# A change to a kernel

A Trainium2 kernel in raw Bass. Each change is traced through the code before it is run; then its result is given, and at the end why.

## The inputs

From the reference program:

~~~python
D_MODEL = 2048
BATCH = 1
SEQ = 256
DEPTH = 1
DEC_BATCH = 8
DEC_SEQ = 4
PAST_LEN = 1024
PAGE_SIZE = 128
HEAD_DIM = 128
N_MIX_HEADS = D_MODEL // HEAD_DIM
MEM_HEADS = 4
FOX_HEADS = (N_MIX_HEADS - MEM_HEADS) // 2
HGRN_HEADS = N_MIX_HEADS - MEM_HEADS - FOX_HEADS
FOX_W = FOX_HEADS * HEAD_DIM
HGRN_W = HGRN_HEADS * HEAD_DIM
MEM_W = MEM_HEADS * HEAD_DIM
MIX_W = FOX_W + HGRN_W + MEM_W
IN_W = 3 * FOX_W + FOX_HEADS + 4 * HGRN_W + MEM_W
MEM_TOKENS = 256
Q_BLOCK = 128
HGRN_CHUNK = 64
N_GROUPS = 4
EXPERTS_PER_GROUP = 8
N_EXPERTS = N_GROUPS * EXPERTS_PER_GROUP
EXPERT_FF = D_MODEL // 4
TOP_K = 2
MOE_BLOCK = 128
EPS = 1e-6
FOX_FORGET_BIAS = 2.0
kernel_name = 'hymba_fox_hgrn2_hier_moe_step'
~~~

The reference program's inputs, by name, type and shape:

~~~text
x_prompt: float32 [1, 256, 2048]
x_sample: float32 [8, 4, 2048]
cache_fox_k: float32 [1, 80, 128, 6, 128]
cache_fox_v: float32 [1, 80, 128, 6, 128]
cache_fox_logf: float32 [1, 80, 128, 6]
cache_mem_k: float32 [1, 8, 256, 4, 128]
cache_mem_v: float32 [1, 8, 256, 4, 128]
state_hgrn: float32 [1, 8, 6, 128, 128]
page_table: int32 [8, 8]
mem_prompt: float32 [1, 256, 2048]
g_attn_norm: float32 [1, 2048]
w_in: float32 [1, 2048, 5894]
b_fox_f: float32 [1, 6]
g_fox_q: float32 [1, 128]
g_fox_k: float32 [1, 128]
lb_logits: float32 [2, 768]
g_hgrn_out: float32 [1, 128]
g_mem_norm: float32 [1, 2048]
w_mem_kv: float32 [1, 2048, 1024]
g_mem_q: float32 [1, 128]
g_mem_k: float32 [1, 128]
w_out: float32 [1, 2048, 2048]
g_ffn_norm: float32 [1, 2048]
w_router_group: float32 [1, 2048, 4]
b_router_group: float32 [1, 4]
w_router_expert: float32 [1, 2048, 32]
b_router_expert: float32 [1, 32]
w_gate_e: float32 [1, 32, 2048, 512]
w_up_e: float32 [1, 32, 2048, 512]
w_down_e: float32 [1, 32, 512, 2048]
~~~

## The kernel

This version passes the check below. Parts that the changes do not touch are left out, as marked.

~~~python
from contextlib import ExitStack
import concourse.bass as bass
from concourse import mybir
D = 2048
P = 128
KC = D // P
SEQ = 256
NB, NL = 8, 4
NS = NB * NL
T = SEQ + NS
TILES = [(0, P), (P, P), (SEQ, NS)]
MEM = 256
HF, HG, HM = 6, 6, 4
FW, MW = HF * P, HM * P
IN_W = 7 * FW + HF + MW
FF_COL = 3 * FW
NPG, PG = 8, 128
POOL = 80
PAST = NPG * PG
KEYS = PAST + NS
CH = 16
NCH = SEQ // CH
NE, NG, EPG = 32, 4, 8
FFW = 512
FB = FFW // P
EPS = 1e-6
SCALE = float(P) ** -0.5
NEG = -1.0e30
HQ, HFG, HI, HGT, FQ, FK, FV, MQ = 0, 6, 12, 18, 24, 30, 36, 42
NBLK = 46
NN = HF + HF + HM + HM + HG
SLOTS = 64
PAIRS = NE // 2
UNITS_PAIR = 12
UPP = 11
def build(nc, x_prompt, x_sample, cache_fox_k, cache_fox_v, cache_fox_logf, cache_mem_k, cache_mem_v,
# ... lines 37 to 42 left out
    ALU, ACT, AX = mybir.AluOpType, mybir.ActivationFunctionType, mybir.AxisListType
    ds = bass.ds
# ... lines 45 to 59 left out
    with ctx:
        ctx.enter_context(nc.allow_non_contiguous_dma(reason="small vectors and column blocks"))
        def sb(name, shape, dt=f32):
            return ctx.enter_context(nc.sbuf_tensor(name, shape, dt))
        def sem(name):
            return ctx.enter_context(nc.semaphore(name))
        ident = sb("ident", [P, P])
# ... lines 67 to 69 left out
        causal = sb("causal", [P, P])
        sel48 = sb("sel48", [NB * HF, NB, HF, NL])
        causal4 = sb("causal4", [NL, NB, NS])
        rep4 = sb("rep4", [NL, HF, NL])
        batch_of = sb("batch_of", [NS, NB])
        chunk_of = sb("chunk_of", [P, P // CH])
        rows = sb("rows", [65, P])
# ... lines 77 to 84 left out
        G_ATT, G_MEM, G_FFN = cols[:, 0:KC], cols[:, KC:2 * KC], cols[:, 2 * KC:3 * KC]
# ... lines 86 to 89 left out
        def view(off, *dims):
            n = 1
            for d in dims:
                n *= d
            a = arena[:, off:off + n]
            if len(dims) == 2:
                return a.rearrange("p (a b) -> p a b", b=dims[1])
            if len(dims) == 3:
                return a.rearrange("p (a b c) -> p a b c", b=dims[1], c=dims[2])
            return a
        RAW = 0
        CAT = RAW + NBLK * T
        MRAW = CAT + KC * T
        MTOK = MRAW + 8 * MEM
        TOK = MTOK + 2 * 1024
        WORK = TOK + 9 * FW
        raw = view(RAW, NBLK, T)
# ... lines 107 to 109 left out
        cat = view(CAT, KC, T)
# ... lines 111 to 113 left out
        ktok, vtok = (view(TOK + n * 3 * FW, 3, FW) for n in range(2))
# ... lines 115 to 117 left out
        WEND = WORK + KC * T + 2 * KC * 384 + KC * HF
        def heads2(n):
            return view(TOK + n * 2 * T, 2, T)
# ... lines 121 to 135 left out
        vpages = view(WORK + 4 * FW, NPG, FW)
        keysT = view(WORK + 12 * FW, HF, PAST)
        dprob = view(WORK + 12 * FW + HF * PAST, KEYS)
        mk_in = view(MRAW, 2, MW)
        mv_in = view(MRAW + 2 * MW, 2, MW)
        mkeysT = view(MRAW + 4 * MW, HM, MEM)
        mprob = view(MRAW + 4 * MW + HM * MEM, MEM)
        dprobT = view(MRAW + 4 * MW + HM * MEM + MEM, 248)
        dpT = dprobT[:, 0:192].rearrange("p (g r) -> p g r", r=24)
        mpT = dprobT[:, 192:224].rearrange("p (g r) -> p g r", r=16)
        npT = dprobT[0:NS, 224:248]
        wo_slot = [view(o, KC, 256) for o in (RAW, WORK, WORK + 4096)]
        attnT = view(WORK + 9216, 2, T)
        h_tok = view(TOK, 3, D)
        UNIT = 4096
        LATE, LATE_END = 5 * UNIT, TOK
        HSC = TOK + 3 * D
        YT = HSC + 3 * D
        UNIT5 = YT + KC * T
        FREE = UNIT5 + UNIT
        unit = [view(o, UNIT) for o in (UNIT, 2 * UNIT, UNIT5, 0, 3 * UNIT, 4 * UNIT)]
        YB = (0, 1, 6, 7)
# ... lines 158 to 169 left out
        def late(*dims):
            nonlocal LATE
            n = 1
            for d in dims:
                n *= d
            LATE += n
            assert LATE <= LATE_END
            return view(LATE - n, *dims)
# ... lines 178 to 197 left out
        HTF = [(t, c, 4) for t in range(2) for c in range(0, KC, 4)] + [(2, 0, KC)]
        HT_FILLS = len(HTF)
        def ht_out(f):
            t, c, m = HTF[f]
            return PS[:, 4 * (f % 2), :].rearrange("p (c t) -> p c t", c=m)[:, :, 0:TILES[t][1]]
        q_rows = sb("q_rows", [P, HF * 28])
        mq_rows = sb("mq_rows", [P, HM * 20])
        sel_b = sb("sel_b", [NB * HF, HF * NL])
        causal_b = view(WORK + 12 * FW + HF * PAST + KEYS, NS)[0:NL]
        nmax = sb("nmax", [P, 4])
        psum_p = sb("psum_p", [P, 4])
# ... lines 209 to 219 left out
        decay = sb("decay", [NB * HF, KEYS])
# ... lines 221 to 223 left out
        PS = ctx.enter_context(nc.psum_tensor("PS", [P, 8, 512], f32))
# ... lines 225 to 347 left out
        v_loaded = sem("v_loaded")
# ... lines 349 to 351 left out
        q_clear = sem("q_clear")
        q_set = sem("q_set")
        d_scored = sem("d_scored")
        d_max = sem("d_max")
        d_exp = sem("d_exp")
        d_rcp = sem("d_rcp")
        d_prob = sem("d_prob")
        d_t = sem("d_t")
        d_tc = sem("d_tc")
        d_pv = sem("d_pv")
        d_out = sem("d_out")
        dve_step = sem("dve_step")
        NORM = [(mem_tok_in[:, 0], P, 3), (mem_tok_in[:, 1], P, 4),
                (x_tok[:, 0], P, 0), (x_tok[:, 1], P, 1), (x_tok[:, 2], NS, 2)]
        FILLS = [(n, c, 4) for n in range(4) for c in range(0, KC, 4)] + [(4, 0, KC)]
        def fill_out(f, w):
            n, c, m = FILLS[f]
            return PS[:, f % 8, :].rearrange("p (c t) -> p c t", c=m)[:, :, 0:w]
        NORMS = [(raw[:, FQ + h, :], T, 0) for h in range(HF)] + [(raw[:, FK + h, :], T, 1) for h in range(HF)] + \
# ... lines 371 to 373 left out
        TOKF = []
# ... lines 375 to 383 left out
        NTF = len(TOKF)
        UNITS = [(True, h, qb) for h in range(HF) for qb in range(2)] + \
                [(False, h, qb) for h in range(HM) for qb in range(2)]
        NU = len(UNITS)
        def width(u):
            fox, h, qb = UNITS[u]
            return (qb + 1) * P if fox else MEM
        ORDER = [3, 4, 5, 0, 1, 2]
        LAST = [FV + h for h in range(HF)] + [MQ + h for h in range(HM)]
        block = ctx.enter_context(nc.Block())
        @block.sync
        def _(sp):
# ... lines 396 to 432 left out
            sp.dma_start(fox_logf_p[0, 0].rearrange("(a t) h -> t a h", t=P), lftok[:, 0:2, :]).then_inc(out_done, 16)
            sp.dma_start(fox_logf_s[0].rearrange("b l h -> (b l) h"), lftok[0:NS, 2, :]).then_inc(out_done, 16)
            no += 2
            sp.dma_start(ptab_row[:, :], page_table.rearrange("(a b) g -> a (b g)", a=1)).then_inc(ptrow_in, 16)
            sp.wait_ge(ptrow_in, 16)
            def load_key_page(b, g, first=False):
                page = sp.value_load(ptab_row[0:1, ds(b * NPG + g, 1)], min_val=0, max_val=POOL - 1)
                if not first:
                    sp.wait_ge(kt_filled, b * 9 + (g - 8))
                sp.dma_start(kpage[g], k_pages[ds(page, 1)].rearrange("g t n -> t (g n)")).then_inc(k_in[g], 16)
            def load_mem_keys(b, first=False):
                if not first:
                    sp.wait_ge(kt_filled, b * 9)
                sp.dma_start(mk_in, cache_mem_k[0][ds(b, 1)].rearrange("b (a t) h d -> t (b a) (h d)", t=P)).then_inc(mk_loaded, 16)
            for g in (0, 1, 2, 5, 6, 7):
                load_key_page(0, g, True)
# ... lines 449 to 456 left out
            sp.wait_ge(hn_done, NN)
            sp.dma_start(wo_slot[0], w_out_d[:, :, 0:256]).then_inc(wo_in[0], 16)
            sp.wait_ge(d_pv, NB)
            for n in (1, 2):
                sp.dma_start(wo_slot[n], w_out_d[:, :, n * 256:(n + 1) * 256]).then_inc(wo_in[n], 16)
            sp.wait_ge(out_done, 16 * no)
            for t, (t0, n) in enumerate(TILES):
# ... lines 464 to 471 left out
            def load_unit(p, u, slot):
                x, half, which = u % 2, (u // 2) % 2, u // 4
                k = (KC, KC, FB)[which] // 2
                src = (w_gate_d, w_up_d, w_down_d)[which][ds(p * 2 + x, 1), :, half * k:(half + 1) * k, :]
                sp.dma_start(unit[slot].rearrange("p (k n) -> p k n", k=k), src.rearrange("e p k n -> p (e k) n")).then_inc(unit_in[slot], 16)
            def ring_loads(p):
                for u in range(UNITS_PAIR):
                    if u < 5:
                        sp.wait_ge(units_used, p * UPP - (4 - u))
                    elif u == 5:
                        sp.wait_ge(yst_filled, p * 4)
                    else:
                        sp.wait_ge(units_used, p * UPP + (u - 5))
                    load_unit(p, u, u % 6)
# ... lines 486 to 528 left out
        def _(pool):
            n_set = 0
            def fill(ap, v):
                nonlocal n_set
                pool.memset(ap, v).then_inc(consts_set, 1)
                n_set += 1
            def pick(ap, op, value, base, pattern, cm):
                nonlocal n_set
                pool.wait_ge(consts_set, n_set)
                pool.affine_select(out=ap, in_=ap, compare_op=op, fill=value, base=base, pattern=pattern,
                                   channel_multiplier=cm).then_inc(consts_set, 1)
                n_set += 1
# ... lines 541 to 557 left out
            pick(sel48[:, :, :, :], ALU.not_equal, 1.0, 0, [[-HF, NB], [-1, HF], [0, NL]], 1)
            pick(causal4[:, :, :], ALU.is_ge, NEG, 0, [[-NL, NB], [1, NS]], 0)
            pick(causal4[:, :, :], ALU.is_ge, NEG, 0, [[NL, NB], [-1, NS]], 1)
            pick(rep4[:, :, :], ALU.not_equal, 1.0, 0, [[0, HF], [-1, NL]], 1)
            pick(batch_of[:, :], ALU.is_ge, 0.0, 0, [[-NL, NB]], 1)
            pick(batch_of[:, :], ALU.is_ge, 0.0, NL - 1, [[NL, NB]], -1)
            pick(chunk_of[:, :], ALU.is_ge, 0.0, 0, [[-CH, P // CH]], 1)
# ... lines 565 to 574 left out
            def states_out(h):
                pool.wait_ge(ds_used, 10 * h + 8)
                pool.dma_start(hgrn_state_p[0, 0, h], states[:, NCH - 1, :]).then_inc(stp_out, 16)
                pool.wait_ge(ds_used, 10 * h + 10)
                pool.dma_start(hgrn_state_s[0, :, h].rearrange("b k v -> k b v"), s_in[h % 2]).then_inc(sts_out[h % 2], 16)
                if h + 2 < HG:
                    pool.wait_ge(sts_out[h % 2], 16 * (h // 2 + 1))
                    pool.dma_start(s_in[h % 2], state_hgrn[0, :, h + 2].rearrange("b k v -> k b v")).then_inc(s_loaded[h % 2], 16)
# ... lines 583 to 598 left out
            def load_values(b, first=False):
                for g in range(NPG):
                    page = pool.value_load(ptab_row[0:1, ds(b * NPG + g, 1)], min_val=0, max_val=POOL - 1)
                    if not first:
                        pool.wait_ge(d_pv, b)
                    pool.dma_start(vpages[:, g, :], v_pages[ds(page, 1)].rearrange("g t n -> t (g n)")).then_inc(v_loaded, 16)
                if first:
                    pool.wait_ge(pa_out, NU)
                else:
                    pool.wait_ge(d_pv, b)
                pool.dma_start(mv_in, cache_mem_v[0][ds(b, 1)].rearrange("b (a t) h d -> t (b a) (h d)", t=P)).then_inc(v_loaded, 16)
# ... lines 610 to 613 left out
        def _(act):
# ... lines 615 to 647 left out
            def block_out(n):
                act.wait_ge(blk_filled, 44 + n + 1)
                act.activation(raw[:, LAST[n], :], PS[:, n % 4, 0:T], ACT.Copy).then_inc(blk_drained, 1)
# ... lines 651 to 694 left out
            for n, (dst, m, srcs) in enumerate(TOKF):
                act.wait_ge(tk_filled, n + 1)
                act.activation(dst, PS[0:m, 2 + n % 2, 0:len(srcs) * P], ACT.Copy).then_inc(tk_drained, 1)
            act.wait_ge(c_filled, 1)
            act.activation(negc[:, :], PS[0:HF, 5, 0:SEQ], ACT.Copy, scale=-1.0).then_inc(negc_set, 1)
            act.wait_ge(dec_filled, 1)
            act.activation(decay[:, :], PS[0:NB * HF, 0:3, :].rearrange("p a b -> p (a b)")[:, 0:KEYS], ACT.Copy).then_inc(decay_set, 1)
            for s in range(NU + 2):
                if s < NU:
# ... lines 704 to 706 left out
                    act.activation(probs[:, s % 2, 0:width(s)], PS[:, s % 2, 0:width(s)], ACT.Exp, bias=nmax[:, s % 2:s % 2 + 1],
                                   accum_out=psum_p[:, s % 2:s % 2 + 1]).then_inc(pa_exp, 1)
                if s >= 2:
                    fox, h, qb = UNITS[s - 2]
                    act.wait_ge(pa_pv, s - 1)
                    act.activation(cat[:, h if fox else 12 + h, qb * P:(qb + 1) * P], PS[:, 4 + s % 2, 0:P], ACT.Copy).then_inc(pa_out, 1)
            def keys_out(b, u, first=False):
                for g in range(9):
                    bank = 2 * ((u + g) % 2)
                    if g == 0 and not first:
                        act.wait_ge(d_scored, b)
                    act.wait_ge(kt_filled, b * 9 + (g + 1))
                    src = PS[:, bank, :].rearrange("p (h t) -> p h t", t=P)
                    if g < NPG:
                        act.activation(keysT[:, 0:4, g * P:(g + 1) * P], src, ACT.Copy).then_inc(kt_act, 1)
                    else:
                        act.activation(mkeysT[:, 0:2, :], PS[:, bank, :].rearrange("p (h t) -> p h t", t=MEM), ACT.Copy).then_inc(kt_act, 1)
            def decode_exp(b, first=False):
                act.wait_ge(d_max, b + 1)
                if not first:
                    act.wait_ge(d_t, b)
                act.activation(dprob[0:24, :], PS[0:24, 4:7, :].rearrange("p a b -> p (a b)")[:, 0:KEYS], ACT.Exp, bias=nmax[0:24, 2:3],
                               accum_out=psum_p[0:24, 2:3])
                act.activation(mprob[0:16, :], PS[0:16, 6, 64:64 + MEM], ACT.Exp, bias=nmax[0:16, 3:4],
                               accum_out=psum_p[0:16, 3:4]).then_inc(d_exp, 1)
            def decode_out(b):
                act.wait_ge(d_pv, b + 1)
                act.activation(cat[:, 0:HF, ds(b * NL + SEQ, NL)], PS[:, 7, 256:280].rearrange("p (h q) -> p h q", q=NL), ACT.Copy)
                act.activation(cat[:, 12:16, ds(b * NL + SEQ, NL)], PS[:, 7, 280:296].rearrange("p (h q) -> p h q", q=NL), ACT.Copy).then_inc(d_out, 1)
            keys_out(0, 0, True)
            decode_exp(0, True)
            keys_out(1, 1)
            decode_out(0)
            with act.Fori(0, 3) as i:
                for u in range(2):
                    decode_exp(i * 2 + (u + 1))
                    keys_out(i * 2 + (u + 2), u)
                    decode_out(i * 2 + (u + 1))
            decode_exp(NB - 1)
            decode_out(NB - 1)
            for n in range(KC):
                act.wait_ge(wo_filled, n + 1)
                if n >= 2:
                    act.wait_ge(at_filled, n - 1)
                act.activation(attnT[:, n % 2, :], PS[:, n % 2, 0:T], ACT.Copy).then_inc(wo_drained, 1)
            act.wait_ge(h_added, 3 * KC)
            for t, (t0, n) in enumerate(TILES):
                if t:
                    act.wait_ge(h_ssq, t)
                act.activation(h_scaled[0:n, t, :], h_tok[0:n, t, :], ACT.Square, accum_out=ssq[0:n, 5 + t:6 + t]).then_inc(h_ssq, 1)
            act.wait_ge(h_ssq, 3)
            for t, (t0, n) in enumerate(TILES):
                act.activation(rstd[0:n, 5 + t:6 + t], ssq[0:n, 5 + t:6 + t], ACT.Sqrt, bias=eps_t[0:n, :], scale=1.0 / D).then_inc(h_sqrt, 1)
            for n, (o, i) in enumerate(((rw[:, :, 0:NG], rw[:, :, 0:NG]), (rw[:, :, 60:61], rw[:, :, 60:61]))):
                act.wait_ge(rt_sub, n + 1)
                act.activation(o, i, ACT.Exp).then_inc(rt_exp, 1)
            def pair_act(p):
                act.wait_ge(units_used, p * UPP + 4)
                act.activation(hS[:, :], PS[:, 0, :], ACT.Silu).then_inc(pair_silu, 1)
                act.wait_ge(ph_filled, p + 1)
                act.activation(hT.rearrange("p k s -> p (k s)"), PS[:, 6, :], ACT.Copy).then_inc(pair_hT, 1)
                act.wait_ge(g_filled, p + 1)
                act.activation(gate_slot[:, :], PS[:, 7, 0:T], ACT.Copy).then_inc(g_copied, 1)
                for n in (0, 2):
                    act.wait_ge(yst_filled, p * 4 + (n + 1))
                    act.activation(yslot[:, n * 512:(n + 1) * 512], PS[:, YB[n], :], ACT.Copy).then_inc(yst_act, 1)
            act.wait_ge(h_out, 48)
            with act.Fori(0, PAIRS) as p:
# ... lines 775 to 786 left out
        def _(dve):
            steps = [0]
            def step(ins):
                steps[0] += 1
                ins.then_inc(dve_step, 1)
                dve.wait_ge(dve_step, steps[0])
# ... lines 793 to 804 left out
            def drain(f):
                n, c, m = FILLS[f]
                w = NORM[n][1]
                dst, g = (memT, G_MEM) if n < 2 else (xT, G_ATT)
                t0 = (n if n < 2 else n - 2) * P
                dve.wait_ge(tT_filled, f + 1)
                dve.tensor_tensor(dst[:, c:c + m, t0:t0 + w], fill_out(f, w),
                                  g[:, c:c + m].rearrange("p (c a) -> p c a", a=1).to_broadcast([P, m, w]),
                                  ALU.mult).then_inc(tT_drained, 1)
# ... lines 814 to 839 left out
            def pr(a):
                return a[:, :, 0:SEQ].rearrange("p h (n t) -> p h n t", t=CH)
            def sa(a):
                return a[:, :, SEQ:T].rearrange("p h (n t) -> p h n t", t=NL)
            def packed(buf, j):
                return buf.rearrange("p h t -> p (h t)")[:, 0:2 * NCH * (CH - j)].rearrange("p (h n t) -> p h n t", h=2, n=NCH)
            S_OFF = [0, 64, 112, 144]
            def spacked(a, j):
                return a[:, S_OFF[j]:S_OFF[j] + 16 * (NL - j)].rearrange("p (h n t) -> p h n t", h=2, n=NB)
            with dve.Fori(0, 3) as g:
                n_step = 0
                def gstep(ins):
                    nonlocal n_step
                    n_step += 1
                    ins.then_inc(hg_step, 1)
                    dve.wait_ge(hg_step, g * G_STEPS + n_step)
# ... lines 856 to 863 left out
                def add_distance(j):
                    dve.wait_ge(intra_filled, g * 17 + (j + 1))
                    o = gO if j == 0 else gTmp
                    dve.tensor_tensor(pr(o)[:, :, :, j:CH], packed(PS[:, 6 + j % 2, :].rearrange("p (h t) -> p h t", h=2), j),
                                      pr(gV)[:, :, :, 0:CH - j], ALU.mult).then_inc(intra_used, 1)
                    dve.wait_ge(intra_used, g * 17 + (j + 2))
                    if j:
                        gstep(dve.tensor_tensor(pr(gO)[:, :, :, j:CH], pr(gO)[:, :, :, j:CH], pr(gTmp)[:, :, :, j:CH], ALU.add))
# ... lines 872 to 915 left out
            def ststep(ins):
                nonlocal n_st
                n_st += 1
                ins.then_inc(st_step, 1)
                dve.wait_ge(st_step, n_st)
            def add_inter(h):
                dve.wait_ge(oi_filled, h + 1)
                o = cat[:, 6 + h, CH:T]
                dve.tensor_tensor(o, o, PS[:, 7, CH:T], ALU.add).then_inc(o_added, 1)
# ... lines 925 to 969 left out
            step(dve.tensor_copy(lftok[:, 0:2, :], PS[:, 4, 0:2 * HF].rearrange("p (t h) -> p t h", h=HF)))
            dve.tensor_copy(lftok[0:NS, 2, :], PS[0:NS, 4, 2 * HF:3 * HF]).then_inc(lft_drained, 1)
            dve.wait_ge(lft_drained, 1)
            dve.tensor_tensor(lfm[:, :, :], lftok[0:NS, 2:3, :].to_broadcast([NS, NB, HF]),
                              batch_of[:, :].rearrange("p (b a) -> p b a", a=1).to_broadcast([NS, NB, HF]),
                              ALU.mult).then_inc(lfm_done, 1)
            for s in range(NU + 2):
# ... lines 977 to 989 left out
                if s < NU:
                    dve.wait_ge(pa_scored, s + 1)
                    if s >= 2:
                        dve.wait_ge(pa_exp, s - 1)
                    dve.tensor_reduce(nmax[:, s % 2:s % 2 + 1], PS[:, s % 2, 0:width(s)], AX.X, ALU.max, negate=True).then_inc(pa_max, 1)
            dve.memset(q_rows[:, :], 0.0).then_inc(q_clear, 1)
            dve.memset(mq_rows[:, :], 0.0).then_inc(q_clear, 1)
            dve.wait_ge(q_clear, 2)
            def queries(b, first=False):
                if not first:
                    dve.wait_ge(d_scored, b)
                q = ds(b * NL + SEQ, NL)
                dve.tensor_copy(q_rows[:, :].rearrange("p (h c) -> p h c", c=28)[:, :, 0:NL], raw[:, FQ:FQ + HF, q])
                dve.tensor_copy(mq_rows[:, :].rearrange("p (h c) -> p h c", c=20)[:, :, 0:NL], raw[:, MQ:MQ + HM, q])
                dve.tensor_copy(causal_b.rearrange("p (a k) -> p a k", a=1), causal4[:, ds(b, 1), :])
                dve.tensor_copy(sel_b[:, :].rearrange("p (a h q) -> p a h q", a=1, q=NL), sel48[:, ds(b, 1), :, :]).then_inc(q_set, 1)
            def keys_out(b, u, gs):
                for g in gs:
                    bank = 2 * ((u + g) % 2) + 1
                    dve.wait_ge(kt_filled, b * 9 + (g + 1))
                    if g < NPG:
                        dve.tensor_copy(keysT[:, 4:6, g * P:(g + 1) * P],
                                        PS[:, bank, 0:2 * P].rearrange("p (h t) -> p h t", t=P)).then_inc(kt_dve, 1)
                    else:
                        dve.tensor_copy(mkeysT[:, 2:4, :], PS[:, bank, :].rearrange("p (h t) -> p h t", t=MEM)).then_inc(kt_dve, 1)
            def decode_max(b):
                dve.wait_ge(d_scored, b + 1)
                dve.tensor_reduce(nmax[0:24, 2:3], PS[0:24, 4:7, :].rearrange("p a b -> p (a b)")[:, 0:KEYS], AX.X, ALU.max, negate=True)
                dve.tensor_reduce(nmax[0:16, 3:4], PS[0:16, 6, 64:64 + MEM], AX.X, ALU.max, negate=True).then_inc(d_max, 1)
            def decode_norm(b):
                dve.wait_ge(d_exp, b + 1)
                dve.reciprocal(psum_p[0:24, 2:3], psum_p[0:24, 2:3])
                dve.reciprocal(psum_p[0:16, 3:4], psum_p[0:16, 3:4]).then_inc(d_rcp, 1)
                dve.wait_ge(d_rcp, b + 1)
                dve.tensor_scalar(dprob[0:24, :], dprob[0:24, :], psum_p[0:24, 2:3], None, ALU.mult)
                dve.tensor_scalar(mprob[0:16, :], mprob[0:16, :], psum_p[0:16, 3:4], None, ALU.mult).then_inc(d_prob, 1)
            def probs_out(b, first=False):
                dve.wait_ge(d_t, b + 1)
                if not first:
                    dve.wait_ge(d_pv, b)
                dve.tensor_copy(dprobT[:, 0:224], PS[:, 7, 0:224])
                dve.tensor_copy(npT, PS[0:NS, 7, 224:248]).then_inc(d_tc, 1)
            queries(0, True)
            keys_out(0, 0, range(9))
            decode_max(0)
            queries(1)
            keys_out(1, 1, range(2))
            decode_norm(0)
            keys_out(1, 1, range(2, 9))
            probs_out(0, True)
            with dve.Fori(0, 3) as i:
                for u in range(2):
                    decode_max(i * 2 + (u + 1))
                    queries(i * 2 + (u + 2))
                    keys_out(i * 2 + (u + 2), u, range(2))
                    decode_norm(i * 2 + (u + 1))
                    keys_out(i * 2 + (u + 2), u, range(2, 9))
                    probs_out(i * 2 + (u + 1))
            decode_max(NB - 1)
            decode_norm(NB - 1)
            probs_out(NB - 1)
            dve.wait_ge(x_again, 48)
            for n in range(KC):
                for t, (t0, w) in enumerate(TILES):
                    dve.wait_ge(at_filled, n + 1)
# ... lines 1055 to 1057 left out
            for t, (t0, w) in enumerate(TILES):
                dve.wait_ge(h_sqrt, t + 1)
                step(dve.reciprocal(rstd[0:w, 5 + t:6 + t], rstd[0:w, 5 + t:6 + t]))
                dve.tensor_scalar(h_scaled[0:w, t, :], h_tok[0:w, t, :], rstd[0:w, 5 + t:6 + t], None, ALU.mult).then_inc(h_scl, 1)
                for f in range(HT_FILLS):
                    ft, c, m = HTF[f]
# ... lines 1064 to 1076 left out
            def bc(a, n):
                return a.to_broadcast([P, 3, n])
# ... lines 1079 to 1082 left out
            def one_hot(out, x, m, tmp):
                n = x.shape[2]
                step(dve.tensor_reduce(m, x, AX.X, ALU.max))
                step(dve.tensor_tensor(out, x, bc(m, n), ALU.is_equal))
                step(dve.tensor_tensor(out, out, first[:, :, 0:n], ALU.mult))
                step(dve.tensor_reduce(tmp, out, AX.X, ALU.max))
                step(dve.tensor_tensor(out, out, bc(tmp, n), ALU.is_equal))
# ... lines 1090 to 1130 left out
            def pick_pair(p):
                for t in range(3):
                    ins = dve.tensor_tensor(pick_tok[:, t, :, :], iota1.rearrange("p (a s) -> p a s", a=1).to_broadcast([P, 2, SLOTS]),
                                            slot_of[:, t, ds(p * 2, 2)].rearrange("p (x a) -> p x a", a=1).to_broadcast([P, 2, SLOTS]),
                                            ALU.is_equal)
                ins.then_inc(picked_set, 1)
            def gathered_out(p):
                for c in range(4):
                    dve.wait_ge(xg_filled, p * 4 + (c + 1))
                    dve.tensor_tensor(xgT[:, 4 * c:4 * c + 4, :], PS[:, 2 + c, :].rearrange("p (c s) -> p c s", s=2 * SLOTS),
                                      G_FFN[:, 4 * c:4 * c + 4].rearrange("p (c a) -> p c a", a=1).to_broadcast([P, 4, 2 * SLOTS]),
                                      ALU.mult).then_inc(xg_drained, 1)
# ... lines 1143 to 1213 left out
        def _(pe):
# ... lines 1215 to 1226 left out
            def project(bank, w, rhs, wt, c, m=P, between=None):
                for k in range(KC):
                    last = pe.matmul(PS[0:m, bank, 0:w], wt[:, k, c:c + m], rhs[:, k, :], start=(k == 0), stop=(k == KC - 1))
                    if between is not None and k < KC - 1:
                        between(k)
                last.then_inc(blk_filled, 1)
# ... lines 1233 to 1250 left out
            def intra(g, j):
                pe.wait_ge(qw_ready, g * CH + min(j + 1, CH))
                pe.wait_ge(intra_used, g * 17 + max(j, 1))
                rhs = gQW[j % 2].rearrange("p h t -> p (h t)")[:, 0:2 * NCH * (CH - j)] if j < CH else gS
                pe.matmul(PS[:, 6 + j % 2, 0:rhs.shape[1]], ones[:, :], rhs, start=True, stop=True).then_inc(intra_filled, 1)
# ... lines 1256 to 1261 left out
                        def between(k, b=b):
                            at = {3: 0, 7: 1, 11: 2, 13: 3}.get(k)
                            if b and at is not None and (at < 3 or b >= 4):
                                intra(g, 3 * (b - 1) + max(b - 4, 0) + at)
                        project(3 * half + n, T, xT, wslot[half], n * P, between=between)
            def values_by_token(f):
                t, c, m = f // 2, (f % 2) * 4, 4 - 2 * (f % 2)
                t0, w = TILES[t]
                if f >= 2:
                    pe.wait_ge(vt_drained, f - 1)
                for a in range(m):
                    last = pe.transpose(PS[0:w, 6 + f % 2, a * P:(a + 1) * P], raw[:, HI + c + a, t0:t0 + w], ident[:, :])
                last.then_inc(vt_filled, 1)
            def keys_by_token(h):
                if h:
                    pe.wait_ge(kt2_drained, h)
                else:
                    pe.wait_ge(vt_drained, 6)
                for t, (t0, w) in enumerate(TILES):
                    last = pe.transpose(PS[0:w, 6, t * P:(t + 1) * P], raw[:, HFG + h, t0:t0 + w], ident[:, :])
                last.then_inc(kt2_filled, 1)
# ... lines 1283 to 1297 left out
            def inter_sample(h):
                pe.wait_ge(s_loaded[h % 2], 16 * (h // 2 + 1))
                if h:
                    pe.wait_ge(o_added, h)
                for b in range(NB):
                    c = SEQ + b * NL
                    last = pe.matmul(PS[:, 7, c:c + NL], s_in[h % 2][:, b, :], raw[:, HQ + h, c:c + NL], start=True, stop=True)
                last.then_inc(os_filled, 1)
            def inter_prompt(h):
                pe.wait_ge(ds_used, 10 * h + 8)
                for n in range(1, NCH):
                    last = pe.matmul(PS[:, 7, n * CH:(n + 1) * CH], states[:, n - 1, :], raw[:, HQ + h, n * CH:(n + 1) * CH],
                                     start=True, stop=True)
                last.then_inc(oi_filled, 1)
# ... lines 1312 to 1411 left out
            pe.wait_ge(pa_out, NU)
            def keys_in(b, u, first=False):
                for g in range(9):
                    bank = 2 * ((u + g) % 2)
                    if g < NPG:
                        pe.wait_ge(k_in[g], b * 16 + (32 if g < 5 else 16))
                    else:
                        pe.wait_ge(mk_loaded, b * 16 + 16)
                    if g >= 2 or not first:
                        pe.wait_ge(kt_act, b * 9 + (g - 1))
                        pe.wait_ge(kt_dve, b * 9 + (g - 1))
                    if g < NPG:
                        for h in range(HF):
                            last = pe.transpose(PS[:, bank + h // 4, (h % 4) * P:(h % 4 + 1) * P],
                                                kpage[g][:, h * P:(h + 1) * P], ident[:, :])
                    else:
                        for h in range(HM):
                            for a in range(2):
                                c = ((h % 2) * 2 + a) * P
                                last = pe.transpose(PS[:, bank + h // 2, c:c + P], mk_in[:, a, h * P:(h + 1) * P], ident[:, :])
                    last.then_inc(kt_filled, 1)
            def decode_scores(b, first=False):
                pe.wait_ge(kt_act, b * 9 + 9)
                pe.wait_ge(kt_dve, b * 9 + 9)
                pe.wait_ge(q_set, b + 1)
                if not first:
                    pe.wait_ge(d_exp, b)
                for c in range(3):
                    w = 512 if c < 2 else NS
                    o = PS[0:24, 4 + c, 0:w]
                    for h in range(HF):
                        k = keysT[:, h, c * 512:c * 512 + w] if c < 2 else raw[:, FK + h, SEQ:T]
                        pe.matmul(o, q_rows[:, h * 24:(h + 1) * 24], k, start=(h == 0), stop=False)
                    pe.matmul(o, sel_b[:, :], decay[:, c * 512:c * 512 + w], start=False, stop=(c < 2))
                pe.matmul(o, rep4[:, :, :].rearrange("p h q -> p (h q)"), causal_b,
                          start=False, stop=True)
                for h in range(HM):
                    last = pe.matmul(PS[0:16, 6, 64:64 + MEM], mq_rows[:, h * 16:(h + 1) * 16], mkeysT[:, h, :],
                                     start=(h == 0), stop=(h == HM - 1))
                last.then_inc(d_scored, 1)
            def decode_values(b, first=False):
                pe.wait_ge(d_prob, b + 1)
                if not first:
                    pe.wait_ge(d_out, b)
                pe.matmul(PS[:, 7, 0:24], dprob[0:24, 0:P], ident[0:24, 0:24], start=True, stop=True)
                for g in range(1, NPG):
                    pe.transpose(PS[:, 7, g * 24:(g + 1) * 24], dprob[0:24, g * P:(g + 1) * P], ident[0:24, 0:24])
                for a in range(2):
                    pe.transpose(PS[:, 7, 192 + a * 16:192 + (a + 1) * 16], mprob[0:16, a * P:(a + 1) * P], ident[0:16, 0:16])
                pe.transpose(PS[0:NS, 7, 224:248], dprob[0:24, PAST:KEYS], ident[0:24, 0:24]).then_inc(d_t, 1)
                pe.wait_ge(d_tc, b + 1)
                pe.wait_ge(v_loaded, b * 144 + 144)
                for h in range(HF):
                    o = PS[:, 7, 256 + h * NL:256 + (h + 1) * NL]
                    for g in range(NPG):
                        pe.matmul(o, vpages[:, g, h * P:(h + 1) * P], dpT[:, g, h * NL:(h + 1) * NL], start=(g == 0), stop=False)
                    pe.matmul(o, vtok[0:NS, 2, h * P:(h + 1) * P], npT[:, h * NL:(h + 1) * NL], start=False, stop=True)
                for h in range(HM):
                    for a in range(2):
                        last = pe.matmul(PS[:, 7, 280 + h * NL:280 + (h + 1) * NL], mv_in[:, a, h * P:(h + 1) * P],
                                         mpT[:, a, h * NL:(h + 1) * NL], start=(a == 0), stop=(a == 1))
                last.then_inc(d_pv, 1)
            keys_in(0, 0, True)
            decode_scores(0, True)
            keys_in(1, 1)
            decode_values(0, True)
            decode_scores(1)
            with pe.Fori(0, 3) as i:
                for u in range(2):
                    keys_in(i * 2 + (u + 2), u)
                    decode_values(i * 2 + (u + 1))
                    decode_scores(i * 2 + (u + 2))
            decode_values(NB - 1)
            def by_token(n):
                pe.wait_ge(wo_drained, n + 1)
                if n >= 2:
                    pe.wait_ge(h_added, 3 * (n - 1))
                for t, (t0, w) in enumerate(TILES):
                    last = pe.transpose(PS[0:w, 2 + n % 2, t * P:(t + 1) * P], attnT[:, n % 2, t0:t0 + w], ident[:, :])
                last.then_inc(at_filled, 1)
            pe.wait_ge(d_out, NB)
            for n in range(KC):
                pe.wait_ge(wo_in[(n // 2) % 3], 16 * (n // 6 + 1))
# ... lines 1495 to 1527 left out
            def gather(p, chunks):
                for c in chunks:
                    o = PS[:, 2 + c // 4, (c % 4) * P:(c % 4 + 1) * P]
                    for t, (t0, w) in enumerate(TILES):
                        last = pe.matmul(o, h_scaled[0:w, t, c * P:(c + 1) * P], pick_tok[0:w, t, :, :].rearrange("p x s -> p (x s)"),
                                         start=(t == 0), stop=(t == 2))
                    if c % 4 == 3:
                        last.then_inc(xg_filled, 1)
# ... lines 1536 to 1652 left out
N_CONSTS = 26
G_STEPS = 42
_INS = ['x_prompt', 'x_sample', 'cache_fox_k', 'cache_fox_v', 'cache_fox_logf', 'cache_mem_k', 'cache_mem_v',
# ... lines 1656 to 1658 left out
_OUTS = [(1, 256, 2048), (8, 4, 2048), (1, 1, 256, 6, 128), (1, 1, 256, 6, 128), (1, 1, 256, 6), (1, 1, 6, 128, 128),
         (1, 1, 256, 4, 128), (1, 1, 256, 4, 128), (1, 8, 4, 6, 128), (1, 8, 4, 6, 128), (1, 8, 4, 6), (1, 8, 6, 128, 128)]
def kernel(**inputs):
# ... lines 1662 to 1667 left out
    for name in _INS:
        a = _np.ascontiguousarray(inputs[name])
        arrays[f"in_{name}_dram"] = a
        args.append(nc.dram_tensor(f"in_{name}_dram", a.shape, _mybir.dt.from_np(a.dtype), kind="ExternalInput").ap())
    for i, shape in enumerate(_OUTS):
        args.append(nc.dram_tensor(f"out_{i}_dram", shape, _mybir.dt.float32, kind="ExternalOutput").ap())
# ... lines 1674 to 1677 left out
~~~

## The check

Each version is built for the chip and then run in the instruction-level simulator with its race detector on. The run must end, and the outputs must be finite and agree with the reference within bounds. A version can fail by a data race, a semaphore race, a deadlock, NaN or inf, wrong values, a read of memory that it has not written, or a refusal by the build. The simulator fills memory that was never written with NaN and refuses most reads of bytes that still belong to an earlier tile. The race detector takes semaphore waits and drains, with what follows from them, as order. Queue order serves between TensorE's matmuls and transposes, except in the row-tile case below; on another engine it does not order a compute instruction's write after an earlier compute instruction's read, whatever the distance. It also counts as data races, when nothing orders them, two engines on one PSUM bank and 32-partition quadrant, reads included; two matmuls from different row tiles of one tiling mode into one bank and quadrant; and two Pool instructions in which different Q7 cores both read or both write the same 16 partitions, the cores being counted from each operand's start partition. A wait on an engine's compute instruction covers its earlier compute instructions. Most reads of SBUF or PSUM bytes last written under another tensor's name are refused, padding included.

## Change 1, to the kernel above

~~~diff
--- before.py
+++ after.py
@@ -70,7 +70,7 @@
         causal = sb("causal", [P, P])
         sel48 = sb("sel48", [NB * HF, NB, HF, NL])
         causal4 = sb("causal4", [NL, NB, NS])
-        rep4 = sb("rep4", [NL, HF, NL])
+        rep4 = sb("rep4", [NL, 8, NL])
         batch_of = sb("batch_of", [NS, NB])
         chunk_of = sb("chunk_of", [P, P // CH])
         rows = sb("rows", [65, P])
@@ -140,10 +140,8 @@
         mv_in = view(MRAW + 2 * MW, 2, MW)
         mkeysT = view(MRAW + 4 * MW, HM, MEM)
         mprob = view(MRAW + 4 * MW + HM * MEM, MEM)
-        dprobT = view(MRAW + 4 * MW + HM * MEM + MEM, 248)
-        dpT = dprobT[:, 0:192].rearrange("p (g r) -> p g r", r=24)
-        mpT = dprobT[:, 192:224].rearrange("p (g r) -> p g r", r=16)
-        npT = dprobT[0:NS, 224:248]
+        dprobT = view(4864, NPG + 3, P)
+        dout = view(4864 + (NPG + 3) * P, 3, P)
         wo_slot = [view(o, KC, 256) for o in (RAW, WORK, WORK + 4096)]
         attnT = view(WORK + 9216, 2, T)
         h_tok = view(TOK, 3, D)
@@ -200,9 +198,8 @@
         def ht_out(f):
             t, c, m = HTF[f]
             return PS[:, 4 * (f % 2), :].rearrange("p (c t) -> p c t", c=m)[:, :, 0:TILES[t][1]]
-        q_rows = sb("q_rows", [P, HF * 28])
-        mq_rows = sb("mq_rows", [P, HM * 20])
-        sel_b = sb("sel_b", [NB * HF, HF * NL])
+        q_rows = sb("q_rows", [P, HF + HM, 32])
+        sel_b = sb("sel_b", [NB * HF, 4, 32])
         causal_b = view(WORK + 12 * FW + HF * PAST + KEYS, NS)[0:NL]
         nmax = sb("nmax", [P, 4])
         psum_p = sb("psum_p", [P, 4])
@@ -355,7 +352,8 @@
         d_max = sem("d_max")
         d_exp = sem("d_exp")
         d_rcp = sem("d_rcp")
-        d_prob = sem("d_prob")
+        d_oc = sem("d_oc")
+        d_ot = sem("d_ot")
         d_t = sem("d_t")
         d_tc = sem("d_tc")
         d_pv = sem("d_pv")
@@ -457,6 +455,7 @@
             sp.wait_ge(hn_done, NN)
             sp.dma_start(wo_slot[0], w_out_d[:, :, 0:256]).then_inc(wo_in[0], 16)
             sp.wait_ge(d_pv, NB)
+            sp.wait_ge(d_ot, NB)
             for n in (1, 2):
                 sp.dma_start(wo_slot[n], w_out_d[:, :, n * 256:(n + 1) * 256]).then_inc(wo_in[n], 16)
             sp.wait_ge(out_done, 16 * no)
@@ -558,7 +557,7 @@
             pick(sel48[:, :, :, :], ALU.not_equal, 1.0, 0, [[-HF, NB], [-1, HF], [0, NL]], 1)
             pick(causal4[:, :, :], ALU.is_ge, NEG, 0, [[-NL, NB], [1, NS]], 0)
             pick(causal4[:, :, :], ALU.is_ge, NEG, 0, [[NL, NB], [-1, NS]], 1)
-            pick(rep4[:, :, :], ALU.not_equal, 1.0, 0, [[0, HF], [-1, NL]], 1)
+            pick(rep4[:, :, :], ALU.not_equal, 1.0, 0, [[0, 8], [-1, NL]], 1)
             pick(batch_of[:, :], ALU.is_ge, 0.0, 0, [[-NL, NB]], 1)
             pick(batch_of[:, :], ALU.is_ge, 0.0, NL - 1, [[NL, NB]], -1)
             pick(chunk_of[:, :], ALU.is_ge, 0.0, 0, [[-CH, P // CH]], 1)
@@ -725,25 +724,35 @@
                 act.wait_ge(d_max, b + 1)
                 if not first:
                     act.wait_ge(d_t, b)
-                act.activation(dprob[0:24, :], PS[0:24, 4:7, :].rearrange("p a b -> p (a b)")[:, 0:KEYS], ACT.Exp, bias=nmax[0:24, 2:3],
-                               accum_out=psum_p[0:24, 2:3])
-                act.activation(mprob[0:16, :], PS[0:16, 6, 64:64 + MEM], ACT.Exp, bias=nmax[0:16, 3:4],
-                               accum_out=psum_p[0:16, 3:4]).then_inc(d_exp, 1)
-            def decode_out(b):
+                    act.wait_ge(d_oc, b)
+                act.activation(dprob, PS[:, 4:7, :].rearrange("p a b -> p (a b)")[:, 0:KEYS], ACT.Exp, bias=nmax[:, 2:3],
+                               accum_out=psum_p[:, 2:3])
+                act.activation(mprob, PS[:, 6, 64:64 + MEM], ACT.Exp, bias=nmax[:, 3:4],
+                               accum_out=psum_p[:, 3:4]).then_inc(d_exp, 1)
+            def probs_out(b):
+                act.wait_ge(d_t, b + 1)
+                act.activation(dprobT[:, 0:4, :], PS[:, 4, :].rearrange("p (g r) -> p g r", r=P), ACT.Copy)
+                act.activation(dprobT[:, NPG:NPG + 2, :], PS[:, 6, 0:2 * P].rearrange("p (g r) -> p g r", r=P), ACT.Copy).then_inc(d_tc, 1)
+            def outputs_out(b):
                 act.wait_ge(d_pv, b + 1)
-                act.activation(cat[:, 0:HF, ds(b * NL + SEQ, NL)], PS[:, 7, 256:280].rearrange("p (h q) -> p h q", q=NL), ACT.Copy)
-                act.activation(cat[:, 12:16, ds(b * NL + SEQ, NL)], PS[:, 7, 280:296].rearrange("p (h q) -> p h q", q=NL), ACT.Copy).then_inc(d_out, 1)
+                act.wait_ge(d_rcp, b + 1)
+                act.activation(dout[:, 0, :], PS[:, 7, 0:P], ACT.Copy, scale=psum_p[:, 2:3])
+                act.activation(dout[0:64, 1, :], PS[0:64, 7, P:2 * P], ACT.Copy, scale=psum_p[0:64, 2:3])
+                act.activation(dout[:, 2, :], PS[:, 7, 2 * P:3 * P], ACT.Copy, scale=psum_p[:, 3:4]).then_inc(d_oc, 1)
             keys_out(0, 0, True)
             decode_exp(0, True)
             keys_out(1, 1)
-            decode_out(0)
+            probs_out(0)
+            outputs_out(0)
             with act.Fori(0, 3) as i:
                 for u in range(2):
                     decode_exp(i * 2 + (u + 1))
                     keys_out(i * 2 + (u + 2), u)
-                    decode_out(i * 2 + (u + 1))
+                    probs_out(i * 2 + (u + 1))
+                    outputs_out(i * 2 + (u + 1))
             decode_exp(NB - 1)
-            decode_out(NB - 1)
+            probs_out(NB - 1)
+            outputs_out(NB - 1)
             for n in range(KC):
                 act.wait_ge(wo_filled, n + 1)
                 if n >= 2:
@@ -992,17 +1001,21 @@
                     if s >= 2:
                         dve.wait_ge(pa_exp, s - 1)
                     dve.tensor_reduce(nmax[:, s % 2:s % 2 + 1], PS[:, s % 2, 0:width(s)], AX.X, ALU.max, negate=True).then_inc(pa_max, 1)
-            dve.memset(q_rows[:, :], 0.0).then_inc(q_clear, 1)
-            dve.memset(mq_rows[:, :], 0.0).then_inc(q_clear, 1)
+            dve.memset(q_rows[:, :, :], 0.0).then_inc(q_clear, 1)
+            dve.memset(sel_b[:, :, :], 0.0).then_inc(q_clear, 1)
             dve.wait_ge(q_clear, 2)
             def queries(b, first=False):
                 if not first:
                     dve.wait_ge(d_scored, b)
                 q = ds(b * NL + SEQ, NL)
-                dve.tensor_copy(q_rows[:, :].rearrange("p (h c) -> p h c", c=28)[:, :, 0:NL], raw[:, FQ:FQ + HF, q])
-                dve.tensor_copy(mq_rows[:, :].rearrange("p (h c) -> p h c", c=20)[:, :, 0:NL], raw[:, MQ:MQ + HM, q])
+                dve.tensor_copy(q_rows[:, 0:4, 0:NL], raw[:, FQ:FQ + 4, q])
+                dve.tensor_copy(q_rows[:, 4:HF, NL:2 * NL], raw[:, FQ + 4:FQ + HF, q])
+                dve.tensor_copy(q_rows[:, HF:HF + HM, 0:NL], raw[:, MQ:MQ + HM, q])
                 dve.tensor_copy(causal_b.rearrange("p (a k) -> p a k", a=1), causal4[:, ds(b, 1), :])
-                dve.tensor_copy(sel_b[:, :].rearrange("p (a h q) -> p a h q", a=1, q=NL), sel48[:, ds(b, 1), :, :]).then_inc(q_set, 1)
+                for j, m in ((0, 4), (1, HF - 4)):
+                    ins = dve.tensor_copy(sel_b[:, 0:m, j * NL:(j + 1) * NL].rearrange("p (a h) q -> p a h q", a=1),
+                                          sel48[:, ds(b, 1), 4 * j:4 * j + m, :])
+                ins.then_inc(q_set, 1)
             def keys_out(b, u, gs):
                 for g in gs:
                     bank = 2 * ((u + g) % 2) + 1
@@ -1014,40 +1027,43 @@
                         dve.tensor_copy(mkeysT[:, 2:4, :], PS[:, bank, :].rearrange("p (h t) -> p h t", t=MEM)).then_inc(kt_dve, 1)
             def decode_max(b):
                 dve.wait_ge(d_scored, b + 1)
-                dve.tensor_reduce(nmax[0:24, 2:3], PS[0:24, 4:7, :].rearrange("p a b -> p (a b)")[:, 0:KEYS], AX.X, ALU.max, negate=True)
-                dve.tensor_reduce(nmax[0:16, 3:4], PS[0:16, 6, 64:64 + MEM], AX.X, ALU.max, negate=True).then_inc(d_max, 1)
-            def decode_norm(b):
+                dve.tensor_reduce(nmax[:, 2:3], PS[:, 4:7, :].rearrange("p a b -> p (a b)")[:, 0:KEYS], AX.X, ALU.max, negate=True)
+                dve.tensor_reduce(nmax[:, 3:4], PS[:, 6, 64:64 + MEM], AX.X, ALU.max, negate=True).then_inc(d_max, 1)
+            def decode_sums(b):
                 dve.wait_ge(d_exp, b + 1)
-                dve.reciprocal(psum_p[0:24, 2:3], psum_p[0:24, 2:3])
-                dve.reciprocal(psum_p[0:16, 3:4], psum_p[0:16, 3:4]).then_inc(d_rcp, 1)
-                dve.wait_ge(d_rcp, b + 1)
-                dve.tensor_scalar(dprob[0:24, :], dprob[0:24, :], psum_p[0:24, 2:3], None, ALU.mult)
-                dve.tensor_scalar(mprob[0:16, :], mprob[0:16, :], psum_p[0:16, 3:4], None, ALU.mult).then_inc(d_prob, 1)
+                dve.reciprocal(psum_p[:, 2:4], psum_p[:, 2:4]).then_inc(d_rcp, 1)
             def probs_out(b, first=False):
                 dve.wait_ge(d_t, b + 1)
-                if not first:
-                    dve.wait_ge(d_pv, b)
-                dve.tensor_copy(dprobT[:, 0:224], PS[:, 7, 0:224])
-                dve.tensor_copy(npT, PS[0:NS, 7, 224:248]).then_inc(d_tc, 1)
+                dve.tensor_copy(dprobT[:, 4:NPG, :], PS[:, 5, :].rearrange("p (g r) -> p g r", r=P))
+                dve.tensor_copy(dprobT[0:NS, NPG + 2, :], PS[0:NS, 6, 2 * P:3 * P]).then_inc(d_tc, 1)
+            def heads_out(b):
+                dve.wait_ge(d_ot, b + 1)
+                o = ds(b * NL + SEQ, NL)
+                dve.tensor_copy(cat[:, 0:4, o], PS[:, 7, 0:P].rearrange("p (h r) -> p h r", r=32)[:, :, 0:NL])
+                dve.tensor_copy(cat[:, 4:HF, o], PS[:, 7, P:P + 64].rearrange("p (h r) -> p h r", r=32)[:, :, NL:2 * NL])
+                dve.tensor_copy(cat[:, 12:16, o], PS[:, 7, 2 * P:3 * P].rearrange("p (h r) -> p h r", r=32)[:, :, 0:NL]).then_inc(d_out, 1)
             queries(0, True)
             keys_out(0, 0, range(9))
             decode_max(0)
             queries(1)
             keys_out(1, 1, range(2))
-            decode_norm(0)
+            decode_sums(0)
             keys_out(1, 1, range(2, 9))
-            probs_out(0, True)
+            probs_out(0)
             with dve.Fori(0, 3) as i:
                 for u in range(2):
                     decode_max(i * 2 + (u + 1))
                     queries(i * 2 + (u + 2))
+                    heads_out(i * 2 + u)
                     keys_out(i * 2 + (u + 2), u, range(2))
-                    decode_norm(i * 2 + (u + 1))
+                    decode_sums(i * 2 + (u + 1))
                     keys_out(i * 2 + (u + 2), u, range(2, 9))
                     probs_out(i * 2 + (u + 1))
             decode_max(NB - 1)
-            decode_norm(NB - 1)
+            heads_out(NB - 2)
+            decode_sums(NB - 1)
             probs_out(NB - 1)
+            heads_out(NB - 1)
             dve.wait_ge(x_again, 48)
             for n in range(KC):
                 for t, (t0, w) in enumerate(TILES):
@@ -1435,53 +1451,67 @@
                 pe.wait_ge(kt_dve, b * 9 + 9)
                 pe.wait_ge(q_set, b + 1)
                 if not first:
-                    pe.wait_ge(d_exp, b)
+                    pe.wait_ge(d_tc, b * 2)
                 for c in range(3):
                     w = 512 if c < 2 else NS
-                    o = PS[0:24, 4 + c, 0:w]
                     for h in range(HF):
+                        i = h % 4
                         k = keysT[:, h, c * 512:c * 512 + w] if c < 2 else raw[:, FK + h, SEQ:T]
-                        pe.matmul(o, q_rows[:, h * 24:(h + 1) * 24], k, start=(h == 0), stop=False)
-                    pe.matmul(o, sel_b[:, :], decay[:, c * 512:c * 512 + w], start=False, stop=(c < 2))
-                pe.matmul(o, rep4[:, :, :].rearrange("p h q -> p (h q)"), causal_b,
-                          start=False, stop=True)
+                        pe.matmul(PS[32 * i:32 * i + 32, 4 + c, 0:w], q_rows[:, h, :], k, start=(h < 4), stop=False)
+                    for i in range(4):
+                        pe.matmul(PS[32 * i:32 * i + 32, 4 + c, 0:w], sel_b[:, i, :], decay[:, c * 512:c * 512 + w],
+                                  start=False, stop=(c < 2))
+                for i in range(4):
+                    pe.matmul(PS[32 * i:32 * i + 32, 6, 0:NS], rep4[:, :, :].rearrange("p h q -> p (h q)"), causal_b,
+                              start=False, stop=True)
                 for h in range(HM):
-                    last = pe.matmul(PS[0:16, 6, 64:64 + MEM], mq_rows[:, h * 16:(h + 1) * 16], mkeysT[:, h, :],
-                                     start=(h == 0), stop=(h == HM - 1))
+                    last = pe.matmul(PS[32 * h:32 * h + 32, 6, 64:64 + MEM], q_rows[:, HF + h, :], mkeysT[:, h, :],
+                                     start=True, stop=True)
                 last.then_inc(d_scored, 1)
             def decode_values(b, first=False):
-                pe.wait_ge(d_prob, b + 1)
+                pe.wait_ge(d_exp, b + 1)
+                for g in range(NPG):
+                    pe.transpose(PS[:, 4 + g // 4, (g % 4) * P:(g % 4 + 1) * P], dprob[:, g * P:(g + 1) * P], ident[:, :])
+                for a in range(2):
+                    pe.transpose(PS[:, 6, a * P:(a + 1) * P], mprob[:, a * P:(a + 1) * P], ident[:, :])
+                pe.transpose(PS[0:NS, 6, 2 * P:3 * P], dprob[:, PAST:KEYS], ident[:, :]).then_inc(d_t, 1)
+                pe.wait_ge(d_tc, b * 2 + 2)
+                pe.wait_ge(v_loaded, b * 144 + 144)
                 if not first:
                     pe.wait_ge(d_out, b)
-                pe.matmul(PS[:, 7, 0:24], dprob[0:24, 0:P], ident[0:24, 0:24], start=True, stop=True)
-                for g in range(1, NPG):
-                    pe.transpose(PS[:, 7, g * 24:(g + 1) * 24], dprob[0:24, g * P:(g + 1) * P], ident[0:24, 0:24])
+                for hs in (range(4), range(4, HF)):
+                    for g in range(NPG + 1):
+                        for h in hs:
+                            i = h % 4
+                            o = PS[32 * i:32 * i + 32, 7, (h // 4) * P:(h // 4 + 1) * P]
+                            if g < NPG:
+                                pe.matmul(o, dprobT[:, g, 32 * i:32 * i + 32], vpages[:, g, h * P:(h + 1) * P], start=(g == 0), stop=False)
+                            else:
+                                pe.matmul(o, dprobT[0:NS, NPG + 2, 32 * i:32 * i + 32], vtok[0:NS, 2, h * P:(h + 1) * P], start=False, stop=True)
                 for a in range(2):
-                    pe.transpose(PS[:, 7, 192 + a * 16:192 + (a + 1) * 16], mprob[0:16, a * P:(a + 1) * P], ident[0:16, 0:16])
-                pe.transpose(PS[0:NS, 7, 224:248], dprob[0:24, PAST:KEYS], ident[0:24, 0:24]).then_inc(d_t, 1)
-                pe.wait_ge(d_tc, b + 1)
-                pe.wait_ge(v_loaded, b * 144 + 144)
-                for h in range(HF):
-                    o = PS[:, 7, 256 + h * NL:256 + (h + 1) * NL]
-                    for g in range(NPG):
-                        pe.matmul(o, vpages[:, g, h * P:(h + 1) * P], dpT[:, g, h * NL:(h + 1) * NL], start=(g == 0), stop=False)
-                    pe.matmul(o, vtok[0:NS, 2, h * P:(h + 1) * P], npT[:, h * NL:(h + 1) * NL], start=False, stop=True)
-                for h in range(HM):
-                    for a in range(2):
-                        last = pe.matmul(PS[:, 7, 280 + h * NL:280 + (h + 1) * NL], mv_in[:, a, h * P:(h + 1) * P],
-                                         mpT[:, a, h * NL:(h + 1) * NL], start=(a == 0), stop=(a == 1))
+                    for h in range(HM):
+                        last = pe.matmul(PS[32 * h:32 * h + 32, 7, 2 * P:3 * P], dprobT[:, NPG + a, 32 * h:32 * h + 32],
+                                         mv_in[:, a, h * P:(h + 1) * P], start=(a == 0), stop=(a == 1))
                 last.then_inc(d_pv, 1)
+            def decode_heads(b):
+                pe.wait_ge(d_oc, b + 1)
+                pe.transpose(PS[:, 7, 0:P], dout[:, 0, :], ident[:, :])
+                pe.transpose(PS[:, 7, P:P + 64], dout[0:64, 1, :], ident[0:64, 0:64])
+                pe.transpose(PS[:, 7, 2 * P:3 * P], dout[:, 2, :], ident[:, :]).then_inc(d_ot, 1)
             keys_in(0, 0, True)
             decode_scores(0, True)
             keys_in(1, 1)
             decode_values(0, True)
             decode_scores(1)
+            decode_heads(0)
             with pe.Fori(0, 3) as i:
                 for u in range(2):
                     keys_in(i * 2 + (u + 2), u)
                     decode_values(i * 2 + (u + 1))
                     decode_scores(i * 2 + (u + 2))
+                    decode_heads(i * 2 + (u + 1))
             decode_values(NB - 1)
+            decode_heads(NB - 1)
             def by_token(n):
                 pe.wait_ge(wo_drained, n + 1)
                 if n >= 2:
~~~

### Trace

1. The hunks, in order.
- `rep4` grows to [4, 8, 4].
- `dprobT` moves to arena 4864 as [P, 11, 128]; `dout` [P, 3, 128] is new behind it.
- `q_rows` becomes [P, 10, 32], `sel_b` [48, 4, 32]; `mq_rows` goes.
- `d_prob` goes; `d_oc` and `d_ot` are new.
- SP adds `wait_ge(d_ot, NB)`.
- The `rep4` pick pattern becomes [0, 8].
- ACT: the exps cover 128 partitions; `probs_out` reads banks 4 and 6; `outputs_out` reads bank 7 into `dout`.
- DVE: new memsets and `queries` layout; `decode_sums`; `probs_out` reads banks 5 and 6; `heads_out` reads bank 7 into `cat`.
- PE: scores go to four quadrants of banks 4 to 6; probability transposes go to banks 4 to 6; values and `decode_heads` use bank 7; `d_tc` counts two per batch.

2. Do the new views overlap live data? `dprobT` spans 4864 to 6272 and `dout` 6272 to 6656. With T = 288 these are `raw` blocks 16 to 23 (HI, HGT). FQ starts at 24·288 = 6912 and `wo_slot[0]` ends at 4096, so both are clear. `unit[0]` (4096 to 8192) overlaps; the unit loads come after the new `d_ot` wait in SP's program. The last reader of HI is in `values_by_token`, whose call lies in lines left out, as do the last readers of HGT and the fill of `rep4`.

3. Is the score layout consistent? Head h < 4 has its queries in columns 0:4 of `q_rows[:, h]`, so it lands in rows 0 to 3 of quadrant h. Heads 4 and 5 use columns 4:8, so rows 4 to 7 of quadrants 0 and 1. `sel_b` with j = 0 fills [0:4, 0:4] and with j = 1 fills [0:2, 4:8], the same layout. The remaining columns are zeroed by the memsets, closed by `dve.wait_ge(q_clear, 2)`. `rep4` flattens to [4, 32], so row r gets mask row r % 4. Padding rows score 0 at the unmasked keys, so their maxima and sums stay finite.

4. Do the accumulation flags clash? `start=(h < 4)` opens each quadrant once per bank, and h = 4, 5, `sel_b` and `rep4` add to it. The Trainium skill, "PSUM — Partial Sum Buffer", states that a starting matmul clears the written bits of the bank only in the quadrants it writes, and leaves the data. The memory scores in bank 6, columns 64:320, start after the group in 0:32 has ended. In bank 7 the group for heads 4 and 5 starts after all nine steps of heads 0 to 3, and the memory group after that. No open group loses its bits. Output partitions are 0, 32, 64, 96, and all operands start at partition 0, so no second row tile appears.

5. Are all PSUM reads written first? The exp reads banks 4 and 5 whole, and bank 6 at 0:32 and 64:320, all on 128 partitions, as step 4 wrote them. `outputs_out` reads bank 7 at 0:128 on all partitions, 128:256 on partitions 0:64 (heads 4, 5), and 256:384. `heads_out` reads 0:128, 128:192 and 256:384, which the three transposes write. `dprobT[0:NS, 10]` is written and read on 32 partitions only. Each read has its writer.

6. Does batch 0 make progress? PE: `decode_scores(0)` gives d_scored = 1. DVE `decode_max(0)` gives d_max = 1, ACT gives d_exp = 1. `keys_in(1)` is drained by ACT's `keys_out(1, 1)` and DVE's two parts. `decode_values(0)` gives d_t = 1, both `probs_out` give d_tc = 2, then d_pv = 1. `decode_scores(1)` waits d_tc ≥ 2 and q_set ≥ 2, both met. ACT has d_rcp = 1, gives d_oc = 1; PE gives d_ot = 1; DVE `heads_out(0)` follows `decode_max(1)` and `queries(2)`, both met by d_scored = 2, and gives d_out = 1. For b = 4: d_tc ≥ 10, d_out ≥ 4 from `heads_out(3)`. For b = 7: d_tc ≥ 16, d_out ≥ 7 from `heads_out(NB - 2)`; `heads_out(7)` brings d_out to 8 for `pe.wait_ge(d_out, NB)`. No cycle forms.

7. Can `d_tc` be met by the wrong pair? An increment for batch b+1 needs d_t = b+2, which PE raises only after passing `pe.wait_ge(d_tc, b * 2 + 2)`. The value 2b+2 therefore means one ACT and one DVE increment per batch.

8. Bank 6 after the transposes. PE ends with `pe.transpose(PS[0:NS, 6, 2 * P:3 * P], ...).then_inc(d_t, 1)`. ACT runs `act.wait_ge(d_t, b + 1)` and then reads `PS[:, 6, 0:2 * P]`, quadrants 0 to 3. DVE runs `dve.wait_ge(d_t, b + 1)` and then reads `PS[0:NS, 6, 2 * P:3 * P]`, quadrant 0. Is one read ordered after the other? For b = 0, ACT's earlier waits are kt_filled ≤ 18, d_scored 1 and d_max 1; DVE's are kt_filled ≤ 18, d_scored 1 and d_exp 1. All these increments precede both reads. Neither engine waits on `d_tc`; only PE does. The removed `dve.wait_ge(d_pv, b)` came from PE and had no ACT link for this batch. So ScalarE and VectorE read bank 6, quadrant 0, with nothing between them. The check counts two engines on one bank and quadrant as a race, reads included, and the Trainium skill, "PSUM — Partial Sum Buffer", reports the collision for a ScalarE read with a VectorE read even at disjoint columns. The first copies, bank 4 on ACT and bank 5 on DVE, are apart; the second pair collides, at every batch from 0.

9. The other handovers.
- Max then exp on banks 4 to 6: `act.wait_ge(d_max, b + 1)`. Transposes over the scores: `pe.wait_ge(d_exp, b + 1)`, which carries d_max.
- The removed `pe.wait_ge(d_exp, b)` in the scores is replaced by d_tc ≥ 2b, which follows both drains.
- `psum_p[:, 2:4]`: accumulate, then `d_exp`, reciprocal, then `d_rcp`, scale read, then `act.wait_ge(d_oc, b)` before the next accumulate.
- `nmax[:, 2:4]` is rewritten after d_scored = b+2, which PE raises after waiting on d_exp = b+1.
- `dprob` rewrite: `act.wait_ge(d_t, b)`. `dprobT` rewrite: d_t = b+1 covers PE's earlier value matmuls. `dout` rewrite: d_pv = b+1 covers `decode_heads(b - 1)`.
- Bank 7: PE write, `d_pv`, ACT read, `d_oc`, PE transposes, `d_ot`, DVE read, `d_out`, next PE write. The chain is unbroken.

10. Weighing. The layouts, flags and counts close, and no deadlock or semaphore ambiguity appears. The unordered pair of bank 6 reads in step 8 holds on every schedule and is met in batch 0. A refusal of the fp32 column-tiled matmuls at partition 96 would come earlier, but the printed lines and the allowed positions give no ground for it. The forecast is a PSUM bank conflict between the two `probs_out` reads of bank 6, reported as a data race.

Verdict before the run: it fails with a data race (chance of passing: 6 in 100).

### Result

The version failed with a data race.

~~~text
PsumBankConflict: PSUM bank conflict (core 0): Activation READ(PS) and the earlier DVE READ(PS) both use PSUM bank 6, partitions 0-31, and nothing orders them: the earlier instruction is DVE instruction #678 and engine Activation is only synchronized with DVE instructions through #674.
Prior Instruction I-3043 : DVE TensorCopy out=[dt.float32@arena_set+6144:[[45888, 32], [1, 128]]] in=[dt.float32@PS_set+3328:[[4096, 32], [1, 128]]]  update:S[d_tc]++1
Current Instruction I-1625 : ACT Activation out=[dt.float32@arena_set+5888:[[45888, 128], [1, 256]]] in=[dt.float32@PS_set+3072:[[4096, 128], [1, 256]], 0, 1, 0] func=ActivationFunctionType.Copy  update:S[d_tc]++1
~~~

## Trying a fix

Step 8 found this: DVE #678 (I-3043) reads bank 6 at byte 3328, ACT I-1625 at 3072, both on partitions 0-31. One engine can drain the bank. Moving the small DVE copy to ACT needs no new wait and keeps one d_tc increment per engine.

~~~diff
--- before.py
+++ after.py
@@ -733,5 +733,6 @@
                 act.wait_ge(d_t, b + 1)
                 act.activation(dprobT[:, 0:4, :], PS[:, 4, :].rearrange("p (g r) -> p g r", r=P), ACT.Copy)
-                act.activation(dprobT[:, NPG:NPG + 2, :], PS[:, 6, 0:2 * P].rearrange("p (g r) -> p g r", r=P), ACT.Copy).then_inc(d_tc, 1)
+                act.activation(dprobT[:, NPG:NPG + 2, :], PS[:, 6, 0:2 * P].rearrange("p (g r) -> p g r", r=P), ACT.Copy)
+                act.activation(dprobT[0:NS, NPG + 2, :], PS[0:NS, 6, 2 * P:3 * P], ACT.Copy).then_inc(d_tc, 1)
             def outputs_out(b):
                 act.wait_ge(d_pv, b + 1)
@@ -1035,6 +1036,5 @@
             def probs_out(b, first=False):
                 dve.wait_ge(d_t, b + 1)
-                dve.tensor_copy(dprobT[:, 4:NPG, :], PS[:, 5, :].rearrange("p (g r) -> p g r", r=P))
-                dve.tensor_copy(dprobT[0:NS, NPG + 2, :], PS[0:NS, 6, 2 * P:3 * P]).then_inc(d_tc, 1)
+                dve.tensor_copy(dprobT[:, 4:NPG, :], PS[:, 5, :].rearrange("p (g r) -> p g r", r=P)).then_inc(d_tc, 1)
             def heads_out(b):
                 dve.wait_ge(d_ot, b + 1)
~~~

ACT now drains banks 4 and 6 and DVE only bank 5, so the two engines share no bank between d_t and d_tc. The last instruction on each engine still raises d_tc, so 2b+2 covers every copy. The risk lies past the point where the run stopped: the value matmuls, the bank 7 handovers, and `dout` over raw blocks whose readers are left out. The printed chains close, which outweighs it. Chance of passing: 84 in 100.

The patched version passed the check.

The patched version passed, so the layouts, counts and handovers that the first run never reached hold in the simulator; it was not run on a chip. The patch cures the fault and gives up only the split of bank 6's drain. Giving the `PS[:, 6, 0:2 * P]` copy to DVE should serve too, with ACT's `d_tc` increment moved to its bank 4 copy and DVE still raising `d_tc` once, after its last copy. The cause's "at byte 3328" is false: 3328 and 3072 both count fp32 elements, bank 6 starting at 6·512 = 3072.

## Why change 1 failed

The rule comes from the check: two engines on one PSUM bank and quadrant need an order, reads included. Before the change, DVE alone drained the transposes, from bank 7. A chip would be harmed too: the Trainium skill, "PSUM — Partial Sum Buffer", reports a collision error and mostly wrong data when such reads overlap in time.

The trace in hindsight. Step 8 decided it, and its finding holds. Step 2 rested on left-out lines: the call of `values_by_token`, which holds the last reader of HI, the last readers of HGT, the fill of `rep4`, and the place of the unit loads in SP's program. The patched version differs only in the two `probs_out`, so its pass settles those doubts for the simulator. It also settles step 10's doubt about a refusal: the matmuls at partition 96 build. The message does not print the batch; batch 0 is likely.

To carry over. When a PSUM drain is split between ScalarE and VectorE behind one shared wait, list the bank and 32-partition quadrant of every read on each engine. Disjoint columns of one bank and quadrant still need a single engine or an order between the two, such as a semaphore wait or a chain of waits.
